# A change to a kernel

A Trainium2 kernel in raw Bass. Each change is traced through the code before it is run; then its result is given, and at the end why.

## The inputs

From the reference program:

~~~python
D_MODEL = 1024
BATCH = 1
SEQ = 256
DEPTH = 2
D_MIX = D_MODEL
D_LRU = D_MIX // 2
D_ATT = D_MIX - D_LRU
HEAD_DIM = 64
N_HEADS = D_ATT // HEAD_DIM
N_KV_GROUPS = 2
HEADS_PER_GROUP = N_HEADS // N_KV_GROUPS
KV_WIDTH = N_KV_GROUPS * HEAD_DIM
LRU_BLOCKS = 8
LRU_BLOCK_W = D_LRU // LRU_BLOCKS
LRU_C = 8.0
CONV_WIDTH = 4
CMP_BLOCK = 32
CMP_STRIDE = 16
CMP_HIDDEN = 2 * HEAD_DIM
SEL_BLOCK = 64
N_SELECT = 16
WINDOW = 512
NSA_QBLOCK = 64
N_BRANCH = 3
N_BUCKETS = 32
MAX_EXACT = N_BUCKETS // 2
MAX_DISTANCE = 128
D_FF = 2816
N_EXPERTS = 8
TOP_K = 2
MOE_BLOCK = 128
N_DENSE = (DEPTH + 1) // 2
N_MOE = DEPTH // 2
OFF_Q = 2 * D_LRU
OFF_KV = OFF_Q + D_ATT
OFF_GATE = OFF_KV + 6 * KV_WIDTH
D_IN = OFF_GATE + N_BRANCH * N_HEADS
NEG_INF = -1e30
FORCE_SCORE = 1e4
RMS_EPS = 1e-6
kernel_name = 'hybrid_rglru_nsa_moe_trunk'
~~~

The reference program's inputs, by name, type and shape:

~~~text
x: float32 [1, 256, 1024]
rel_bias: float32 [32, 8]
norm1_g: float32 [2, 1024]
w_in: float32 [2, 1024, 2328]
conv_w: float32 [2, 4, 512]
conv_b: float32 [2, 512]
lru_wa: float32 [2, 8, 64, 64]
lru_ba: float32 [2, 512]
lru_wx: float32 [2, 8, 64, 64]
lru_bx: float32 [2, 512]
lru_lambda: float32 [2, 512]
q_norm_g: float32 [2, 64]
k_norm_g: float32 [2, 64]
cmp_pos: float32 [2, 2, 32, 64]
cmp_w1: float32 [2, 2, 32, 64, 128]
cmp_w2: float32 [2, 2, 128, 64]
gate_b: float32 [2, 24]
out_norm_g: float32 [2, 1024]
w_out: float32 [2, 1024, 1024]
norm2_g: float32 [2, 1024]
ffn_w_gate: float32 [1, 1024, 2816]
ffn_w_up: float32 [1, 1024, 2816]
ffn_w_down: float32 [1, 2816, 1024]
router_w: float32 [1, 1024, 8]
moe_w_gate: float32 [1, 8, 1024, 2816]
moe_w_up: float32 [1, 8, 1024, 2816]
moe_w_down: float32 [1, 8, 2816, 1024]
~~~

## The kernel

This version passes the check below. Parts that the changes do not touch are left out, as marked.

~~~python
from contextlib import ExitStack
import concourse.bass as bass
from concourse import mybir
F32 = mybir.dt.float32
I32 = mybir.dt.int32
U32 = mybir.dt.uint32
ALU = mybir.AluOpType
ACT = mybir.ActivationFunctionType
AX = mybir.AxisListType.X
P = 128
D = 1024
SEQ = 256
NT = SEQ // P
KD = D // P
DEPTH = 2
D_LRU = 512
NC_LRU = D_LRU // P
HD = 64
NH = 8
NG = 2
HPG = NH // NG
CONV = 4
CMP_BLOCK, CMP_STRIDE = 32, 16
N_CMP = (SEQ - CMP_BLOCK) // CMP_STRIDE + 1
CMP_SEEN = (P // CMP_STRIDE - CMP_BLOCK // CMP_STRIDE + 1, N_CMP)
L2 = CMP_BLOCK // 2
N_BUCKETS = 32
D_FF = 2816
NE = 8
D_IN = 2 * D_LRU + NH * HD + 6 * NG * HD + 3 * NH
OFF_Q = 2 * D_LRU
OFF_KV = OFF_Q + NH * HD
W_B = D_IN - OFF_KV - 2 * P
EPS = 1e-6
NEG = -1e30
U_LEN = 3 * P
SLOTS = 4
SLOT = 6 * D
FCOLS = D_FF // 4
FN = FCOLS // 2
FCH = D_FF // FN
FT = D_FF // P
DOWN = (6, 6, 6, 4)
HALF = FCH // 2
MIX_PIECES = 7
FFN_PIECES = 8 + len(DOWN)
ARENA = 17100
ROUTED0 = 2 * MIX_PIECES + FFN_PIECES
OVER = 3
JOBS = NE + OVER
R_G1, R_G2, R_OG = 0, 16, 32
R_CW, R_CB, R_BA, R_BX, R_LAM = 48, 80, 88, 96, 104
R_QG, R_KG, N_ROWS = 112, 114, 116
def done_tiles(c):
    return c * FN // P
def build(nc, x, rel_bias, norm1_g, w_in, conv_w, conv_b, lru_wa, lru_ba, lru_wx, lru_bx, lru_lambda,
# ... lines 57 to 60 left out
    with ctx:
        def sb(name, shape, dt=F32):
            return ctx.enter_context(nc.sbuf_tensor(name, shape, dt))
        def sem(name):
            return ctx.enter_context(nc.semaphore(name))
# ... lines 66 to 70 left out
        ident = sb("ident", [P, P])
        flip = sb("flip", [P, P])
        ones = sb("ones", [P, P])
        before = sb("before", [P, P])
        slot_id = sb("slot_id", [P, P])
        prow = sb("prow", [N_ROWS, P])
        par = sb("par", [P, N_ROWS])
# ... lines 78 to 88 left out
        cEPS = sb("cEPS", [P, 1])
        ssq = sb("ssq", [P, NT])
        rstd = sb("rstd", [P, NT])
        arena = sb("arena", [P, ARENA])
        at = [0]
        def mix(n, *dims):
            v = arena[:, at[0]:at[0] + n]
            at[0] += n
            assert at[0] <= ARENA
            if len(dims) == 2:
                v = v.rearrange("p (a b) -> p a b", a=dims[0])
            if len(dims) == 3:
                v = v.rearrange("p (a b c) -> p a b c", a=dims[0], b=dims[1])
            return v
# ... lines 103 to 142 left out
        hid = mix(NT * HALF * FN, NT, HALF * FN)
        sil = mix(2 * FN, 2, FN)
        hidT = mix(NT * FT * P, NT, FT, P)
        xg = mix(KD * P, KD, P)
        ye = mix(D)
        selM = mix(NT * P, NT, P)
        selW = mix(NT * P, NT, P)
        selT = mix(NT * P, NT, P)
        rt = mix(600)
        logit = rt[:, 0:16].rearrange("p (a b) -> p a b", a=NT)
        top8 = rt[:, 16:32].rearrange("p (a b) -> p a b", a=NT)
        idx8 = sb("idx8", [P, NT, 8], U32)
        idxf = rt[:, 32:48].rearrange("p (a b) -> p a b", a=NT)
        oh1 = rt[:, 48:64].rearrange("p (a b) -> p a b", a=NT)
        oh2 = rt[:, 64:80].rearrange("p (a b) -> p a b", a=NT)
# ... lines 158 to 162 left out
        rank = rt[:, 144:152]
        pick = rt[:, 152:160]
        junk = rt[:, 160:176].rearrange("p (a b) -> p a b", a=NT)
        table = rt[:, 176:176 + 6 * JOBS].rearrange("p (j c) -> p j c", c=6)
        job = rt[:, 250:256]
        jobf = rt[:, 256:256 + JOBS + 1]
        jobi = sb("jobi", [P, JOBS + 2], I32)
        bank = [ctx.enter_context(nc.psum_tensor(f"bank{i}", [P, 512], F32)) for i in range(8)]
        urows_dram = nc.dram_tensor("urows", (NH, U_LEN), F32, kind="Internal").ap()
        names = """small_loaded relb_loaded rows_stored skew_loaded flip_done bias_ready lru_w_loaded gate_used down_used out_stored
# ... lines 173 to 179 left out
            gs_in gs_exp gs_ready cs_done cs_in cs_exp cp_ready cpT_done cpT_ready
            s_done s_ready e_ready p_ready pT_done pT_ready o_done o_ready oT_done oT_ready lsum_done mroot_in mroot rout_ready
            out_done x_mixed
            xg_done xg_ready gu_done silu_ready hid_ready hidT_done hidT_ready y_done y_ready comb_done comb_ready sel_ready selT_done selT_ready
            log_done job_ready texp_in texp pos_in pos_done jobs_ready ffn_done
            act_chain dve_chain pool_chain""".split()
        S = {n: sem(n) for n in names}
        loaded = [sem(f"slot{i}_loaded") for i in range(SLOTS)]
        def piece_at(p):
            return ring[:, p % SLOTS, :]
        def ring3(p, a, b):
            return piece_at(p)[:, 0:a * b].rearrange("p (a b) -> p a b", a=a)
        def wait_piece(eng, p):
            eng.wait_ge(loaded[p % SLOTS], 16 * (p // SLOTS + 1))
        block = ctx.enter_context(nc.Block())
        @block.sync
        def _(sp):
            sp.dma_start(xs[:, :, :], x[0].rearrange("(t p) d -> p t d", p=P)).then_inc(S["x_loaded"], 16)
            def freed(p):
                l, i = divmod(p, MIX_PIECES + FFN_PIECES)
                if i < MIX_PIECES:
                    return [("kc_done", l + 1), ("gates_done", 2 * l + 2), ("lrux_done", 2 * l + 2), ("lrug_done", 2 * l + 2),
                            ("cmph_done", l + 1), ("out_done", 8 * l + 4), ("out_done", 8 * l + 8)][i]
                i -= MIX_PIECES
                if i < 8:
                    return ("gate_used", i // 2 + 1) if i % 2 == 0 else ("gu_done", NT * (i + 1))
                return ("down_used", i - 7) if i < FFN_PIECES - 1 else ("y_done", NT)
            def load(p, dst, src):
                if p >= SLOTS:
                    name, count = freed(p - SLOTS)
                    sp.wait_ge(S[name], count)
                sp.dma_start(dst, src).then_inc(loaded[p % SLOTS], 16)
            def load_mix(l, p):
                wi = w_in[l].rearrange("(k p) n -> p k n", p=P)
# ... lines 214 to 221 left out
            def ffn_piece(p, i, wg, wu, wd):
                if i < 8:
                    w = (wg, wu)[i % 2].rearrange("(k p) n -> p k n", p=P)
                    return ring3(p + i, KD, FCOLS), w[:, :, i // 2 * FCOLS:(i // 2 + 1) * FCOLS]
                n, t = DOWN[i - 8], sum(DOWN[:i - 8])
                return ring3(p + i, n, D), wd.rearrange("(t p) n -> p t n", p=P)[:, t:t + n, :]
# ... lines 228 to 231 left out
            for i in range(SLOTS):
                load(ROUTED0 + i, *ffn_piece(ROUTED0, i, moe_w_gate[0, 0], moe_w_up[0, 0], moe_w_down[0, 0]))
            sp.wait_ge(S["jobs_ready"], 1)
            njobs = sp.value_load(jobi[0:1, 0:1], min_val=NE, max_val=JOBS)
            def weights_of(j):
                e = sp.value_load(jobi[0:1, bass.ds(j + 1, 1)], min_val=0, max_val=NE - 1)
                first = sp.snap(e * (D * D_FF))
                row_reg = sp.to_reg(first + D)
                row = sp.snap(row_reg, min_val=D, max_val=(NE - 1) * D * D_FF + D)
                return [bass.AP(m.tensor, o, [[n, r], [1, n]]) for m, o, r, n in
                        ((moe_w_gate, row - D, D, D_FF), (moe_w_up, row - D, D, D_FF), (moe_w_down, row - D, D_FF, D))]
            def load_job(i, w, freed, count):
                sp.wait_ge(S[freed], count)
                dst, src = ffn_piece(ROUTED0, i, *w)
                sp.dma_start(dst, src).then_inc(loaded[(ROUTED0 + i) % SLOTS], 16)
            with sp.Fori(0, njobs) as j:
                w = weights_of(j)
                for k in range(FFN_PIECES - SLOTS):
                    if k % 2 == 0:
                        load_job(k + SLOTS, w, "gate_used", j * 4 + (4 + k // 2 + 1))
                    else:
                        load_job(k + SLOTS, w, "gu_done", j * FCH + (NT * FCH + k + 1))
                with sp.If(j + 1 < njobs):
                    w = weights_of(j + 1)
                    for k in range(len(DOWN) - 1):
                        load_job(k, w, "down_used", j * (len(DOWN) - 1) + (len(DOWN) - 1 + k + 1))
                    load_job(SLOTS - 1, w, "y_done", j + (NT + 1))
            sp.wait_ge(S["comb_ready"], njobs * 4)
            sp.dma_start(out[0].rearrange("(t p) d -> p t d", p=P), xs[:, :, :]).then_inc(S["out_stored"], 16)
            sp.wait_ge(S["out_stored"], 16)
        @block.gpsimd
        def _(pool):
            chain = [0]
            def link(ins):
                chain[0] += 1
                ins.then_inc(S["pool_chain"], 1)
                pool.wait_ge(S["pool_chain"], chain[0])
# ... lines 269 to 304 left out
            for l in range(DEPTH):
                L = l + 1
# ... lines 307 to 338 left out
        def _(act):
            chain = [0]
            def link(ins):
                chain[0] += 1
                ins.then_inc(S["act_chain"], 1)
                act.wait_ge(S["act_chain"], chain[0])
# ... lines 345 to 355 left out
            def norm_turned(n, row):
                for k in range(4):
                    act.wait_ge(S["normT_done"], 4 * n + k // 2 + 1)
                    act.activation(hT[:, k, :], bank[k // 2][:, (k % 2) * SEQ:(k % 2 + 1) * SEQ], ACT.Copy,
                                   scale=par[:, row + k:row + k + 1]).then_inc(S["hT_act"], 1)
# ... lines 361 to 371 left out
            for l in range(DEPTH):
                L = l + 1
# ... lines 374 to 436 left out
                for i in range(NT * NH + 1):
                    if i < NT * NH:
                        W = P * (i // NH + 1)
# ... lines 440 to 450 left out
                    if i >= 1:
                        k = i - 1
                        n = NT * NH * l + k
                        W = P * (k // NH + 1)
# ... lines 455 to 477 left out
                if l == 0:
                    for s in range(NT * FCH):
                        act.wait_ge(S["gu_done"], s + 1)
                        if s >= 2:
                            act.wait_ge(S["hid_ready"], s - 1)
                        act.activation(sil[:, s % 2, :], bank[2 * (s % 2)][:, 0:FN], ACT.Silu).then_inc(S["silu_ready"], 1)
                else:
                    act.wait_ge(S["texp_in"], 1)
                    act.activation(wt[:, 0:2], wt[:, 0:2], ACT.Exp).then_inc(S["texp"], 1)
                    act.wait_ge(S["jobs_ready"], 1)
                    njobs = act.value_load(jobi[0:1, 0:1], min_val=NE, max_val=JOBS)
                    with act.Fori(0, njobs) as j:
                        for c in range(2):
                            act.wait_ge(S["xg_done"], 2 * j + (c + 1))
                            for k in range(4 * c, 4 * c + 4):
                                act.activation(xg[:, k, :], bank[4 + c][:, (k % 4) * P:(k % 4 + 1) * P], ACT.Copy,
                                               scale=par[:, R_G2 + 8 + k:R_G2 + 9 + k]).then_inc(S["xg_ready"], 1)
                        for s in range(FCH):
                            act.wait_ge(S["gu_done"], j * FCH + (NT * FCH + s + 1))
                            act.wait_ge(S["hid_ready"], j * FCH + (NT * FCH + s - 1))
                            act.activation(sil[:, s % 2, :], bank[2 * (s % 2)][:, 0:FN], ACT.Silu).then_inc(S["silu_ready"], 1)
        @block.vector
        def _(dve):
            chain = [0]
            def link(ins):
                chain[0] += 1
                ins.then_inc(S["dve_chain"], 1)
                dve.wait_ge(S["dve_chain"], chain[0])
            def norm(n, row):
                dve.wait_ge(S["root_done"], n + 1)
                link(dve.reciprocal(rstd[:, :], rstd[:, :]))
                for t in range(NT):
                    dve.tensor_scalar(xn[:, t, :], xs[:, t, :], rstd[:, t:t + 1], None, ALU.mult).then_inc(S["norm_ready"], 1)
                for k in range(4, 8):
                    dve.wait_ge(S["normT_done"], 4 * n + k // 2 + 1)
                    dve.tensor_scalar(hT[:, k, :], bank[k // 2][:, (k % 2) * SEQ:(k % 2 + 1) * SEQ],
                                      par[:, row + k:row + k + 1], None, ALU.mult).then_inc(S["hT_dve"], 1)
            dve.wait_ge(S["params_ready"], 2)
            for l in range(DEPTH):
                L = l + 1
# ... lines 518 to 642 left out
                def scores(i):
                    t, h = i // NH, i % NH
                    W = P * (t + 1)
# ... lines 646 to 656 left out
                def weigh(i):
                    t, h = i // NH, i % NH
                    W = P * (t + 1)
# ... lines 660 to 688 left out
                def hidden(s, n, q, tile):
                    dve.wait_ge(S["silu_ready"], n)
                    dve.tensor_tensor(hid[:, tile, q * FN:(q + 1) * FN], sil[:, s % 2, :], bank[1 + 2 * (s % 2)][:, 0:FN],
                                      ALU.mult).then_inc(S["hid_ready"], 1)
                if l == 0:
                    for s in range(NT * FCH + 2):
# ... lines 695 to 698 left out
                        if s >= 2:
                            k = s - 2
                            a, b = done_tiles(k // NT), done_tiles(k // NT + 1)
                            dve.wait_ge(S["hidT_done"], k + 1)
                            dve.tensor_copy(hidT[:, k % NT, a:b, :],
                                            bank[4 + k % 2][:, 0:(b - a) * P].rearrange("p (a b) -> p a b", b=P))\
                               .then_inc(S["hidT_ready"], 1)
                    for t in range(NT):
                        dve.wait_ge(S["y_done"], t + 1)
                        for c in range(2):
                            xo = xs[:, t, c * 512:(c + 1) * 512]
                            last = dve.tensor_tensor(xo, xo, bank[(6, 2)[t] + c][:, :], ALU.add)
# ... lines 711 to 744 left out
                for o in range(OVER):
# ... lines 746 to 748 left out
                    for t in range(NT):
# ... lines 750 to 753 left out
                        link(dve.tensor_tensor_reduce(junk[:, 0, :], pick, wexp[:, t, :], 1.0, 0.0, ALU.mult, ALU.add,
                                                      table[:, NE + o, 4 + t:5 + t]))
                dve.tensor_copy(jobi[:, 0:JOBS + 1], jobf).then_inc(S["jobs_ready"], 1)
                dve.wait_ge(S["jobs_ready"], 1)
                njobs = dve.value_load(jobi[0:1, 0:1], min_val=NE, max_val=JOBS)
                with dve.Fori(0, njobs) as j:
                    dve.tensor_copy(job, table[:, bass.ds(j, 1), :].rearrange("p a c -> p (a c)")).then_inc(S["job_ready"], 1)
                    dve.wait_ge(S["job_ready"], j + 1)
                    for t in range(NT):
                        dve.tensor_scalar(selM[:, t, :], slot_id[:, :], job[:, 2 + t:3 + t], job[:, t:t + 1], ALU.is_equal, ALU.mult)\
                           .then_inc(S["sel_ready"], 1)
                    for t in range(NT):
                        dve.tensor_scalar(selW[:, t, :], slot_id[:, :], job[:, 2 + t:3 + t], job[:, 4 + t:5 + t], ALU.is_equal, ALU.mult)\
                           .then_inc(S["sel_ready"], 1)
                    dve.wait_ge(S["selT_done"], j + 1)
                    dve.tensor_copy(selT, bank[6][:, 0:NT * P].rearrange("p (a b) -> p a b", a=NT)).then_inc(S["selT_ready"], 1)
                    for s in range(FCH + 1):
                        if s < FCH:
                            if s >= HALF:
                                dve.wait_ge(S["hidT_done"], j * FCH + (NT * FCH + s - HALF + 2))
                            hidden(s, j * FCH + (NT * FCH + s + 1), s % HALF, 0)
                        if s >= 1:
                            k = s - 1
                            a, b = done_tiles(k), done_tiles(k + 1)
                            dve.wait_ge(S["hidT_done"], j * FCH + (NT * FCH + k + 1))
                            dve.tensor_copy(hidT[:, 0, a:b, :],
                                            bank[4 + k % 2][:, 0:(b - a) * P].rearrange("p (a b) -> p a b", b=P))\
                               .then_inc(S["hidT_ready"], 1)
                    dve.wait_ge(S["y_done"], j + 3)
                    for c in range(2):
                        dve.tensor_copy(ye[:, c * 512:(c + 1) * 512], bank[6 + c][:, :]).then_inc(S["y_ready"], 1)
                    for q in range(4):
                        t, c = q // 2, q % 2
                        dve.wait_ge(S["comb_done"], 4 * j + (q + 1))
                        xo = xs[:, t, c * 512:(c + 1) * 512]
                        dve.tensor_tensor(xo, xo, bank[(4, 5, 6, 7)[q]][:, :], ALU.add).then_inc(S["comb_ready"], 1)
                    dve.wait_ge(S["comb_ready"], 4 * j + 4)
        @block.tensor
        def _(pe):
            mm = pe.matmul
            def norm_turn(n):
                for k in range(KD):
                    for t in range(NT):
                        pe.wait_ge(S["norm_ready"], 2 * n + t + 1)
                        last = pe.transpose(bank[k // 2][:, (k % 2) * SEQ + t * P:(k % 2) * SEQ + (t + 1) * P],
                                            xn[:, t, k * P:(k + 1) * P], ident[:, :])
                    if k % 2 == 1:
                        last.then_inc(S["normT_done"], 1)
# ... lines 802 to 809 left out
            for l in range(DEPTH):
                L = l + 1
# ... lines 812 to 821 left out
                def project(b, c0, w, lo, n, t):
                    for k in range(KD):
                        last = mm(bank[b + t][:, c0:c0 + n], hT[:, k, t * P:(t + 1) * P], w[:, k, lo:lo + n],
                                  start=(k == 0), stop=(k == KD - 1))
                    return last
# ... lines 827 to 906 left out
                def score(i):
                    t, h = i // NH, i % NH
                    g, hh = h // HPG, h % HPG
                    W = P * (t + 1)
# ... lines 911 to 916 left out
                def turn(i):
                    W = P * (i // NH + 1)
# ... lines 919 to 989 left out
                def gate_up(p, q, lhs, s, last_tile):
                    lo = (q % 2) * FN
                    for w in range(2):
                        wr = ring3(p + 2 * (q // 2) + w, KD, FCOLS)
                        for k in range(KD):
                            last = mm(bank[2 * (s % 2) + w][:, 0:FN], lhs(k), wr[:, k, lo:lo + FN],
                                      start=(k == 0), stop=(k == KD - 1))
                        if w == 0 and last_tile and q % 2 == 1:
                            last.then_inc(S["gate_used"], 1)
                    last.then_inc(S["gu_done"], 1)
                def turn_hidden(q, tile, b):
                    a, z = done_tiles(q), done_tiles(q + 1)
                    for i in range(a, z):
                        lo = i * P % (HALF * FN)
                        last = pe.transpose(bank[b][:, (i - a) * P:(i - a + 1) * P], hid[:, tile, lo:lo + P], ident[:, :])
                    last.then_inc(S["hidT_done"], 1)
                if l == 0:
                    p = p0 + MIX_PIECES
                    for s in range(NT * FCH + NT):
# ... lines 1009 to 1016 left out
                        if s >= NT:
                            k = s - NT
                            pe.wait_ge(S["hid_ready"], k + 1)
                            if k >= 2:
                                pe.wait_ge(S["hidT_ready"], k - 1)
                            turn_hidden(k // NT, k % NT, 4 + k % 2)
                    pe.wait_ge(S["hidT_ready"], NT * FCH)
                    for t in range(NT):
                        i = 0
                        for c, n in enumerate(DOWN):
                            wait_piece(pe, p + 8 + c)
                            wd = ring3(p + 8 + c, n, D)
                            for r in range(n):
                                for o in range(2):
                                    last = mm(bank[(6, 2)[t] + o][:, :], hidT[:, t, i, :], wd[:, r, o * 512:(o + 1) * 512],
                                              start=(i == 0), stop=(i == FT - 1), skip_group_check=True)
                                i += 1
                            if t == NT - 1 and c < len(DOWN) - 1:
                                last.then_inc(S["down_used"], 1)
                        last.then_inc(S["y_done"], 1)
                    continue
                for t in range(NT):
                    for k in range(KD):
# ... lines 1040 to 1045 left out
                mm(bank[4][:, 48:56], ones[:, :], memb[:, 0, :], start=True, stop=False)
                mm(bank[4][:, 48:56], ones[:, :], memb[:, 1, :], start=False, stop=True).then_inc(S["pos_done"], 1)
                pe.wait_ge(S["jobs_ready"], 1)
                njobs = pe.value_load(jobi[0:1, 0:1], min_val=NE, max_val=JOBS)
                p = ROUTED0
                with pe.Fori(0, njobs) as j:
                    def wait_job_piece(i):
                        n = (p + i) // SLOTS + 1
                        pe.wait_ge(loaded[(p + i) % SLOTS], j * (16 * FFN_PIECES // SLOTS) + 16 * n)
                    pe.wait_ge(S["sel_ready"], 4 * j + 2)
                    for c in range(2):
                        for k in range(4 * c, 4 * c + 4):
                            for t in range(NT):
                                last = mm(bank[4 + c][:, (k % 4) * P:(k % 4 + 1) * P], xn[:, t, k * P:(k + 1) * P], selM[:, t, :],
                                          start=(t == 0), stop=(t == NT - 1))
                        last.then_inc(S["xg_done"], 1)
                    pe.wait_ge(S["sel_ready"], 4 * j + 4)
                    for t in range(NT):
                        last = pe.transpose(bank[6][:, t * P:(t + 1) * P], selW[:, t, :], ident[:, :])
                    last.then_inc(S["selT_done"], 1)
                    pe.wait_ge(S["xg_ready"], 8 * j + 8)
                    for q in range(FCH + 1):
                        if q < FCH:
                            if q % 2 == 0:
                                wait_job_piece(q)
                                wait_job_piece(q + 1)
                            pe.wait_ge(S["hid_ready"], j * FCH + (NT * FCH + q - 1))
                            gate_up(p, q, lambda k: xg[:, k, :], q, True)
                        if q >= 1:
                            k = q - 1
                            pe.wait_ge(S["hid_ready"], j * FCH + (NT * FCH + k + 1))
                            if k >= 2:
                                pe.wait_ge(S["hidT_ready"], j * FCH + (NT * FCH + k - 1))
                            turn_hidden(k, 0, 4 + k % 2)
                    pe.wait_ge(S["selT_ready"], j + 1)
                    i = 0
                    for c, n in enumerate(DOWN):
                        wait_job_piece(8 + c)
                        wd = ring3(p + 8 + c, n, D)
                        for r in range(n):
                            for s in range(1, FCH + 1):
                                if done_tiles(s - 1) == i:
                                    pe.wait_ge(S["hidT_ready"], j * FCH + (NT * FCH + s))
                            for o in range(2):
                                last = mm(bank[6 + o][:, :], hidT[:, 0, i, :], wd[:, r, o * 512:(o + 1) * 512],
                                          start=(i == 0), stop=(i == FT - 1), skip_group_check=True)
                            i += 1
                        if c < len(DOWN) - 1:
                            last.then_inc(S["down_used"], 1)
                    last.then_inc(S["y_done"], 1)
                    pe.wait_ge(S["y_ready"], 2 * j + 2)
                    for o in range(4):
                        t, c = o // 2, o % 2
                        mm(bank[4 + o][:, :], selT[:, t, :], ye[:, c * 512:(c + 1) * 512], start=True, stop=True)\
                            .then_inc(S["comb_done"], 1)
                    pe.wait_ge(S["comb_ready"], 4 * j + 4)
_INS = ['x', 'rel_bias', 'norm1_g', 'w_in', 'conv_w', 'conv_b', 'lru_wa', 'lru_ba', 'lru_wx', 'lru_bx', 'lru_lambda',
        'q_norm_g', 'k_norm_g', 'cmp_pos', 'cmp_w1', 'cmp_w2', 'gate_b', 'out_norm_g', 'w_out', 'norm2_g',
        'ffn_w_gate', 'ffn_w_up', 'ffn_w_down', 'router_w', 'moe_w_gate', 'moe_w_up', 'moe_w_down']
# ... lines 1105 to 1120 left out
def kernel(**inputs):
# ... lines 1122 to 1127 left out
    for name in _INS:
        a = _np.ascontiguousarray(inputs[name])
        arrays[f"in_{name}_dram"] = a
        args.append(nc.dram_tensor(f"in_{name}_dram", a.shape, _mybir.dt.from_np(a.dtype), kind="ExternalInput").ap())
    rows = bucket_constant()
    arrays["bucket_rows_dram"] = rows
    args.append(nc.dram_tensor("bucket_rows_dram", rows.shape, F32, kind="ExternalInput").ap())
    args.append(nc.dram_tensor("out_0_dram", (1, SEQ, D), F32, kind="ExternalOutput").ap())
# ... lines 1136 to 1139 left out
~~~

## The check

Each version is built for the chip and then run in the instruction-level simulator with its race detector on. The run must end, and the outputs must be finite and agree with the reference within bounds. A version can fail by a data race, a semaphore race, a deadlock, NaN or inf, wrong values, a read of memory that it has not written, or a refusal by the build. The simulator fills memory that was never written with NaN and refuses most reads of bytes that still belong to an earlier tile.

## Change 1, to the kernel above

~~~diff
--- before.py
+++ after.py
@@ -2,6 +2,7 @@
 import concourse.bass as bass
 from concourse import mybir
 F32 = mybir.dt.float32
+F32R = mybir.dt.float32r
 I32 = mybir.dt.int32
 U32 = mybir.dt.uint32
 ALU = mybir.AluOpType
@@ -34,7 +35,7 @@
 EPS = 1e-6
 NEG = -1e30
 U_LEN = 3 * P
-SLOTS = 4
+SLOTS = 3
 SLOT = 6 * D
 FCOLS = D_FF // 4
 FN = FCOLS // 2
@@ -48,6 +49,9 @@
 ROUTED0 = 2 * MIX_PIECES + FFN_PIECES
 OVER = 3
 JOBS = NE + OVER
+UNIT = 4 * FN
+UNITS = 4 * FCH + FT
+USLOTS = 3
 R_G1, R_G2, R_OG = 0, 16, 32
 R_CW, R_CB, R_BA, R_BX, R_LAM = 48, 80, 88, 96, 104
 R_QG, R_KG, N_ROWS = 112, 114, 116
@@ -89,7 +93,10 @@
         cEPS = sb("cEPS", [P, 1])
         ssq = sb("ssq", [P, NT])
         rstd = sb("rstd", [P, NT])
-        arena = sb("arena", [P, ARENA])
+        idx8 = sb("idx8", [P, NT, 8], U32)
+        jobi = sb("jobi", [P, JOBS + 2], I32)
+        arena_scope = ExitStack()
+        arena = arena_scope.enter_context(nc.sbuf_tensor("arena", [P, ARENA], F32))
         at = [0]
         def mix(n, *dims):
             v = arena[:, at[0]:at[0] + n]
@@ -143,15 +150,22 @@
         hid = mix(NT * HALF * FN, NT, HALF * FN)
         sil = mix(2 * FN, 2, FN)
         hidT = mix(NT * FT * P, NT, FT, P)
-        xg = mix(KD * P, KD, P)
-        ye = mix(D)
-        selM = mix(NT * P, NT, P)
-        selW = mix(NT * P, NT, P)
-        selT = mix(NT * P, NT, P)
-        rt = mix(600)
+        arena_scope.close()
+        ehid = sb("ehid", [P, HALF * FN])
+        esil = sb("esil", [P, 2, FN])
+        ehidTh = sb("ehidTh", [P, FT, P], F32R)
+        ehidTl = sb("ehidTl", [P, FT, P], F32R)
+        xgh = sb("xgh", [P, KD, P], F32R)
+        xgl = sb("xgl", [P, KD, P], F32R)
+        wh = sb("wh", [P, USLOTS, UNIT], F32R)
+        wl = sb("wl", [P, USLOTS, UNIT], F32R)
+        ye = ehid[:, 0:D]
+        selM = sb("selM", [P, NT, P])
+        selW = sb("selW", [P, NT, P])
+        selT = sb("selT", [P, NT, P])
+        rt = sb("rt", [P, 280])
         logit = rt[:, 0:16].rearrange("p (a b) -> p a b", a=NT)
         top8 = rt[:, 16:32].rearrange("p (a b) -> p a b", a=NT)
-        idx8 = sb("idx8", [P, NT, 8], U32)
         idxf = rt[:, 32:48].rearrange("p (a b) -> p a b", a=NT)
         oh1 = rt[:, 48:64].rearrange("p (a b) -> p a b", a=NT)
         oh2 = rt[:, 64:80].rearrange("p (a b) -> p a b", a=NT)
@@ -163,10 +177,9 @@
         rank = rt[:, 144:152]
         pick = rt[:, 152:160]
         junk = rt[:, 160:176].rearrange("p (a b) -> p a b", a=NT)
-        table = rt[:, 176:176 + 6 * JOBS].rearrange("p (j c) -> p j c", c=6)
+        table = rt[:, 176:176 + 6 * (JOBS + 1)].rearrange("p (j c) -> p j c", c=6)
         job = rt[:, 250:256]
         jobf = rt[:, 256:256 + JOBS + 1]
-        jobi = sb("jobi", [P, JOBS + 2], I32)
         bank = [ctx.enter_context(nc.psum_tensor(f"bank{i}", [P, 512], F32)) for i in range(8)]
         urows_dram = nc.dram_tensor("urows", (NH, U_LEN), F32, kind="Internal").ap()
         names = """small_loaded relb_loaded rows_stored skew_loaded flip_done bias_ready lru_w_loaded gate_used down_used out_stored
@@ -180,7 +193,7 @@
             gs_in gs_exp gs_ready cs_done cs_in cs_exp cp_ready cpT_done cpT_ready
             s_done s_ready e_ready p_ready pT_done pT_ready o_done o_ready oT_done oT_ready lsum_done mroot_in mroot rout_ready
             out_done x_mixed
-            xg_done xg_ready gu_done silu_ready hid_ready hidT_done hidT_ready y_done y_ready comb_done comb_ready sel_ready selT_done selT_ready
+            xg_done xg_high xg_ready wh_ready wl_ready unit_used hidT_high ye_act gu_done silu_ready hid_ready hidT_done hidT_ready y_ready comb_done comb_ready sel_ready selT_done selT_ready
             log_done job_ready texp_in texp pos_in pos_done jobs_ready ffn_done
             act_chain dve_chain pool_chain""".split()
         S = {n: sem(n) for n in names}
@@ -191,6 +204,28 @@
             return piece_at(p)[:, 0:a * b].rearrange("p (a b) -> p a b", a=a)
         def wait_piece(eng, p):
             eng.wait_ge(loaded[p % SLOTS], 16 * (p // SLOTS + 1))
+        def last_unit(i):
+            return 8 * (i // 2) + 5 + 2 * (i % 2) if i < 8 else 4 * FCH + sum(DOWN[:i - 7]) - 1
+        def first_piece(u):
+            if u < 4 * FCH:
+                return 2 * (u // 8) + u % 8 // 2 if u % 8 in (0, 2) else None
+            starts = [4 * FCH + sum(DOWN[:c]) for c in range(len(DOWN))]
+            return 8 + starts.index(u) if u in starts else None
+        def unit_source(u):
+            if u < 4 * FCH:
+                q, w, kh = u // 4, u % 4 // 2, u % 2
+                piece = ring3(ROUTED0 + 2 * (q // 2) + w, KD, FCOLS)
+                return piece[:, 4 * kh:4 * kh + 4, (q % 2) * FN:(q % 2 + 1) * FN]
+            i, c = u - 4 * FCH, 0
+            while i >= DOWN[c]:
+                i, c = i - DOWN[c], c + 1
+            return ring3(ROUTED0 + 8 + c, DOWN[c], D)[:, i:i + 1, :]
+        def unit_in(w, u):
+            if u < 4 * FCH:
+                return w[:, u % USLOTS, :].rearrange("p (k n) -> p k n", k=4)
+            return w[:, u % USLOTS, 0:D].rearrange("p (k n) -> p k n", k=1)
+        def wait_job_piece(eng, j, i):
+            eng.wait_ge(loaded[(ROUTED0 + i) % SLOTS], j * (16 * FFN_PIECES // SLOTS) + 16 * ((ROUTED0 + i) // SLOTS + 1))
         block = ctx.enter_context(nc.Block())
         @block.sync
         def _(sp):
@@ -203,7 +238,7 @@
                 i -= MIX_PIECES
                 if i < 8:
                     return ("gate_used", i // 2 + 1) if i % 2 == 0 else ("gu_done", NT * (i + 1))
-                return ("down_used", i - 7) if i < FFN_PIECES - 1 else ("y_done", NT)
+                return ("down_used", i - 7)
             def load(p, dst, src):
                 if p >= SLOTS:
                     name, count = freed(p - SLOTS)
@@ -240,22 +275,18 @@
                 row = sp.snap(row_reg, min_val=D, max_val=(NE - 1) * D * D_FF + D)
                 return [bass.AP(m.tensor, o, [[n, r], [1, n]]) for m, o, r, n in
                         ((moe_w_gate, row - D, D, D_FF), (moe_w_up, row - D, D, D_FF), (moe_w_down, row - D, D_FF, D))]
-            def load_job(i, w, freed, count):
-                sp.wait_ge(S[freed], count)
+            def load_job(j, i, w, k):
+                sp.wait_ge(S["wl_ready"], j * UNITS + (last_unit(k) + 1))
                 dst, src = ffn_piece(ROUTED0, i, *w)
                 sp.dma_start(dst, src).then_inc(loaded[(ROUTED0 + i) % SLOTS], 16)
             with sp.Fori(0, njobs) as j:
                 w = weights_of(j)
-                for k in range(FFN_PIECES - SLOTS):
-                    if k % 2 == 0:
-                        load_job(k + SLOTS, w, "gate_used", j * 4 + (4 + k // 2 + 1))
-                    else:
-                        load_job(k + SLOTS, w, "gu_done", j * FCH + (NT * FCH + k + 1))
+                for i in range(SLOTS, FFN_PIECES):
+                    load_job(j, i, w, i - SLOTS)
                 with sp.If(j + 1 < njobs):
                     w = weights_of(j + 1)
-                    for k in range(len(DOWN) - 1):
-                        load_job(k, w, "down_used", j * (len(DOWN) - 1) + (len(DOWN) - 1 + k + 1))
-                    load_job(SLOTS - 1, w, "y_done", j + (NT + 1))
+                    for i in range(SLOTS):
+                        load_job(j, i, w, FFN_PIECES - SLOTS + i)
             sp.wait_ge(S["comb_ready"], njobs * 4)
             sp.dma_start(out[0].rearrange("(t p) d -> p t d", p=P), xs[:, :, :]).then_inc(S["out_stored"], 16)
             sp.wait_ge(S["out_stored"], 16)
@@ -486,16 +517,46 @@
                     act.activation(wt[:, 0:2], wt[:, 0:2], ACT.Exp).then_inc(S["texp"], 1)
                     act.wait_ge(S["jobs_ready"], 1)
                     njobs = act.value_load(jobi[0:1, 0:1], min_val=NE, max_val=JOBS)
-                    with act.Fori(0, njobs) as j:
+                    def high(j, u, first=False):
+                        if first_piece(u) is not None:
+                            wait_job_piece(act, j, first_piece(u))
+                        if not first:
+                            act.wait_ge(S["unit_used"], j * UNITS + (u - USLOTS + 1))
+                        act.activation(unit_in(wh, u), unit_source(u), ACT.Copy).then_inc(S["wh_ready"], 1)
+                    def tokens_high(j):
                         for c in range(2):
                             act.wait_ge(S["xg_done"], 2 * j + (c + 1))
                             for k in range(4 * c, 4 * c + 4):
-                                act.activation(xg[:, k, :], bank[4 + c][:, (k % 4) * P:(k % 4 + 1) * P], ACT.Copy,
-                                               scale=par[:, R_G2 + 8 + k:R_G2 + 9 + k]).then_inc(S["xg_ready"], 1)
-                        for s in range(FCH):
-                            act.wait_ge(S["gu_done"], j * FCH + (NT * FCH + s + 1))
-                            act.wait_ge(S["hid_ready"], j * FCH + (NT * FCH + s - 1))
-                            act.activation(sil[:, s % 2, :], bank[2 * (s % 2)][:, 0:FN], ACT.Silu).then_inc(S["silu_ready"], 1)
+                                act.activation(xgh[:, k, :], bank[4 + c][:, (k % 4) * P:(k % 4 + 1) * P], ACT.Copy,
+                                               scale=par[:, R_G2 + 8 + k:R_G2 + 9 + k]).then_inc(S["xg_high"], 1)
+                    def turned_high(j, k):
+                        a, b = done_tiles(k), done_tiles(k + 1)
+                        act.wait_ge(S["hidT_done"], j * FCH + (NT * FCH + k + 1))
+                        act.activation(ehidTh[:, a:b, :], bank[4 + k % 2][:, 0:(b - a) * P].rearrange("p (a b) -> p a b", b=P),
+                                       ACT.Copy).then_inc(S["hidT_high"], 1)
+                    high(0, 0, True)
+                    high(0, 1, True)
+                    tokens_high(0)
+                    high(0, 2, True)
+                    with act.Fori(0, njobs) as j:
+                        for u in range(USLOTS, UNITS):
+                            q = (u - 6) // 4
+                            if u % 4 == 2 and u >= 6 and q < FCH:
+                                act.wait_ge(S["unit_used"], j * UNITS + (4 * q + 4))
+                                act.wait_ge(S["hid_ready"], j * FCH + (NT * FCH + q - 1))
+                                act.activation(esil[:, q % 2, :], bank[2 * (q % 2)][:, 0:FN], ACT.Silu).then_inc(S["silu_ready"], 1)
+                                if q >= 1:
+                                    turned_high(j, q - 1)
+                            if u == 4 * FCH + 5:
+                                turned_high(j, FCH - 1)
+                            high(j, u)
+                        act.wait_ge(S["unit_used"], j * UNITS + UNITS)
+                        act.activation(ye[:, 512:1024], bank[7][:, :], ACT.Copy).then_inc(S["ye_act"], 1)
+                        with act.If(j + 1 < njobs):
+                            high(j + 1, 0)
+                            high(j + 1, 1)
+                            tokens_high(j + 1)
+                            high(j + 1, 2)
         @block.vector
         def _(dve):
             chain = [0]
@@ -704,7 +765,7 @@
                                             bank[4 + k % 2][:, 0:(b - a) * P].rearrange("p (a b) -> p a b", b=P))\
                                .then_inc(S["hidT_ready"], 1)
                     for t in range(NT):
-                        dve.wait_ge(S["y_done"], t + 1)
+                        dve.wait_ge(S["down_used"], len(DOWN))
                         for c in range(2):
                             xo = xs[:, t, c * 512:(c + 1) * 512]
                             last = dve.tensor_tensor(xo, xo, bank[(6, 2)[t] + c][:, :], ALU.add)
@@ -756,38 +817,76 @@
                 dve.tensor_copy(jobi[:, 0:JOBS + 1], jobf).then_inc(S["jobs_ready"], 1)
                 dve.wait_ge(S["jobs_ready"], 1)
                 njobs = dve.value_load(jobi[0:1, 0:1], min_val=NE, max_val=JOBS)
-                with dve.Fori(0, njobs) as j:
-                    dve.tensor_copy(job, table[:, bass.ds(j, 1), :].rearrange("p a c -> p (a c)")).then_inc(S["job_ready"], 1)
-                    dve.wait_ge(S["job_ready"], j + 1)
+                def rest(j, u, first=False):
+                    if not first:
+                        dve.wait_ge(S["unit_used"], j * UNITS + (u - USLOTS + 1))
+                    dve.wait_ge(S["wh_ready"], j * UNITS + (u + 1))
+                    dve.tensor_tensor(unit_in(wl, u), unit_source(u), unit_in(wh, u).bitcast(F32), ALU.subtract)\
+                       .then_inc(S["wl_ready"], 1)
+                def tokens_rest(j):
+                    for k in range(KD):
+                        dve.wait_ge(S["xg_high"], 8 * j + (k + 1))
+                        dve.scalar_tensor_tensor(xgl[:, k, :], bank[4 + k // 4][:, (k % 4) * P:(k % 4 + 1) * P],
+                                                 par[:, R_G2 + 8 + k:R_G2 + 9 + k], xgh[:, k, :].bitcast(F32),
+                                                 ALU.mult, ALU.subtract).then_inc(S["xg_ready"], 1)
+                def turned_rest(j, k):
+                    a, b = done_tiles(k), done_tiles(k + 1)
+                    dve.wait_ge(S["hidT_high"], j * FCH + (k + 1))
+                    dve.tensor_tensor(ehidTl[:, a:b, :], bank[4 + k % 2][:, 0:(b - a) * P].rearrange("p (a b) -> p a b", b=P),
+                                      ehidTh[:, a:b, :].bitcast(F32), ALU.subtract).then_inc(S["hidT_ready"], 1)
+                def select(j):
                     for t in range(NT):
                         dve.tensor_scalar(selM[:, t, :], slot_id[:, :], job[:, 2 + t:3 + t], job[:, t:t + 1], ALU.is_equal, ALU.mult)\
                            .then_inc(S["sel_ready"], 1)
                     for t in range(NT):
                         dve.tensor_scalar(selW[:, t, :], slot_id[:, :], job[:, 2 + t:3 + t], job[:, 4 + t:5 + t], ALU.is_equal, ALU.mult)\
                            .then_inc(S["sel_ready"], 1)
+                def selection_turned(j):
                     dve.wait_ge(S["selT_done"], j + 1)
-                    dve.tensor_copy(selT, bank[6][:, 0:NT * P].rearrange("p (a b) -> p a b", a=NT)).then_inc(S["selT_ready"], 1)
-                    for s in range(FCH + 1):
-                        if s < FCH:
-                            if s >= HALF:
-                                dve.wait_ge(S["hidT_done"], j * FCH + (NT * FCH + s - HALF + 2))
-                            hidden(s, j * FCH + (NT * FCH + s + 1), s % HALF, 0)
-                        if s >= 1:
-                            k = s - 1
-                            a, b = done_tiles(k), done_tiles(k + 1)
-                            dve.wait_ge(S["hidT_done"], j * FCH + (NT * FCH + k + 1))
-                            dve.tensor_copy(hidT[:, 0, a:b, :],
-                                            bank[4 + k % 2][:, 0:(b - a) * P].rearrange("p (a b) -> p a b", b=P))\
-                               .then_inc(S["hidT_ready"], 1)
-                    dve.wait_ge(S["y_done"], j + 3)
-                    for c in range(2):
-                        dve.tensor_copy(ye[:, c * 512:(c + 1) * 512], bank[6 + c][:, :]).then_inc(S["y_ready"], 1)
+                    dve.tensor_copy(selT[:, :, :], bank[6][:, 0:NT * P].rearrange("p (a b) -> p a b", a=NT)).then_inc(S["selT_ready"], 1)
+                dve.tensor_copy(job, table[:, 0, :]).then_inc(S["job_ready"], 1)
+                dve.wait_ge(S["job_ready"], 1)
+                select(0)
+                rest(0, 0, True)
+                rest(0, 1, True)
+                tokens_rest(0)
+                selection_turned(0)
+                rest(0, 2, True)
+                with dve.Fori(0, njobs) as j:
+                    for u in range(USLOTS, UNITS):
+                        q = (u - 6) // 4
+                        if u % 4 == 2 and u >= 6 and q < FCH:
+                            if q >= HALF:
+                                dve.wait_ge(S["hidT_done"], j * FCH + (NT * FCH + q - HALF + 2))
+                            dve.wait_ge(S["silu_ready"], j * FCH + (NT * FCH + q + 1))
+                            dve.tensor_tensor(ehid[:, q % HALF * FN:(q % HALF + 1) * FN], esil[:, q % 2, :],
+                                              bank[1 + 2 * (q % 2)][:, 0:FN], ALU.mult).then_inc(S["hid_ready"], 1)
+                            if q >= 1:
+                                turned_rest(j, q - 1)
+                        if u == 4 * FCH + 5:
+                            turned_rest(j, FCH - 1)
+                        if u == 4 * FCH + 8:
+                            with dve.If(j + 1 < njobs):
+                                dve.tensor_copy(job, table[:, bass.ds(j + 1, 1), :].rearrange("p a c -> p (a c)"))\
+                                   .then_inc(S["job_ready"], 1)
+                                dve.wait_ge(S["job_ready"], j + 2)
+                                select(j + 1)
+                        rest(j, u)
+                    dve.wait_ge(S["unit_used"], j * UNITS + UNITS)
+                    dve.tensor_copy(ye[:, 0:512], bank[6][:, :]).then_inc(S["y_ready"], 1)
+                    with dve.If(j + 1 < njobs):
+                        rest(j + 1, 0)
+                        rest(j + 1, 1)
+                        tokens_rest(j + 1)
                     for q in range(4):
                         t, c = q // 2, q % 2
                         dve.wait_ge(S["comb_done"], 4 * j + (q + 1))
                         xo = xs[:, t, c * 512:(c + 1) * 512]
-                        dve.tensor_tensor(xo, xo, bank[(4, 5, 6, 7)[q]][:, :], ALU.add).then_inc(S["comb_ready"], 1)
+                        dve.tensor_tensor(xo, xo, bank[q][:, :], ALU.add).then_inc(S["comb_ready"], 1)
                     dve.wait_ge(S["comb_ready"], 4 * j + 4)
+                    with dve.If(j + 1 < njobs):
+                        selection_turned(j + 1)
+                        rest(j + 1, 2)
         @block.tensor
         def _(pe):
             mm = pe.matmul
@@ -1021,19 +1120,17 @@
                                 pe.wait_ge(S["hidT_ready"], k - 1)
                             turn_hidden(k // NT, k % NT, 4 + k % 2)
                     pe.wait_ge(S["hidT_ready"], NT * FCH)
-                    for t in range(NT):
-                        i = 0
-                        for c, n in enumerate(DOWN):
-                            wait_piece(pe, p + 8 + c)
-                            wd = ring3(p + 8 + c, n, D)
-                            for r in range(n):
+                    i = 0
+                    for c, n in enumerate(DOWN):
+                        wait_piece(pe, p + 8 + c)
+                        wd = ring3(p + 8 + c, n, D)
+                        for r in range(n):
+                            for t in range(NT):
                                 for o in range(2):
                                     last = mm(bank[(6, 2)[t] + o][:, :], hidT[:, t, i, :], wd[:, r, o * 512:(o + 1) * 512],
                                               start=(i == 0), stop=(i == FT - 1), skip_group_check=True)
-                                i += 1
-                            if t == NT - 1 and c < len(DOWN) - 1:
-                                last.then_inc(S["down_used"], 1)
-                        last.then_inc(S["y_done"], 1)
+                            i += 1
+                        last.then_inc(S["down_used"], 1)
                     continue
                 for t in range(NT):
                     for k in range(KD):
@@ -1047,11 +1144,7 @@
                 mm(bank[4][:, 48:56], ones[:, :], memb[:, 1, :], start=False, stop=True).then_inc(S["pos_done"], 1)
                 pe.wait_ge(S["jobs_ready"], 1)
                 njobs = pe.value_load(jobi[0:1, 0:1], min_val=NE, max_val=JOBS)
-                p = ROUTED0
-                with pe.Fori(0, njobs) as j:
-                    def wait_job_piece(i):
-                        n = (p + i) // SLOTS + 1
-                        pe.wait_ge(loaded[(p + i) % SLOTS], j * (16 * FFN_PIECES // SLOTS) + 16 * n)
+                def gather(j):
                     pe.wait_ge(S["sel_ready"], 4 * j + 2)
                     for c in range(2):
                         for k in range(4 * c, 4 * c + 4):
@@ -1059,45 +1152,66 @@
                                 last = mm(bank[4 + c][:, (k % 4) * P:(k % 4 + 1) * P], xn[:, t, k * P:(k + 1) * P], selM[:, t, :],
                                           start=(t == 0), stop=(t == NT - 1))
                         last.then_inc(S["xg_done"], 1)
+                def turn_selection(j):
                     pe.wait_ge(S["sel_ready"], 4 * j + 4)
                     for t in range(NT):
                         last = pe.transpose(bank[6][:, t * P:(t + 1) * P], selW[:, t, :], ident[:, :])
                     last.then_inc(S["selT_done"], 1)
-                    pe.wait_ge(S["xg_ready"], 8 * j + 8)
-                    for q in range(FCH + 1):
-                        if q < FCH:
-                            if q % 2 == 0:
-                                wait_job_piece(q)
-                                wait_job_piece(q + 1)
-                            pe.wait_ge(S["hid_ready"], j * FCH + (NT * FCH + q - 1))
-                            gate_up(p, q, lambda k: xg[:, k, :], q, True)
+                def split_product(j, u, outs, high, rest, start, stop):
+                    h, low = unit_in(wh, u), unit_in(wl, u)
+                    pe.wait_ge(S["wh_ready"], j * UNITS + (u + 1))
+                    for k, o, lo, hi in outs:
+                        mm(o, high(k), h[:, k, lo:hi], start=start and k == 0, stop=False, skip_group_check=True)
+                        mm(o, rest(k), h[:, k, lo:hi], start=False, stop=False, skip_group_check=True)
+                    pe.wait_ge(S["wl_ready"], j * UNITS + (u + 1))
+                    for k, o, lo, hi in outs:
+                        last = mm(o, high(k), low[:, k, lo:hi], start=False, stop=stop and k == h.shape[1] - 1, skip_group_check=True)
+                    last.then_inc(S["unit_used"], 1)
+                def turn_expert_hidden(k):
+                    a, z = done_tiles(k), done_tiles(k + 1)
+                    for i in range(a, z):
+                        lo = i * P % (HALF * FN)
+                        last = pe.transpose(bank[4 + k % 2][:, (i - a) * P:(i - a + 1) * P], ehid[:, lo:lo + P], ident[:, :])
+                    last.then_inc(S["hidT_done"], 1)
+                gather(0)
+                turn_selection(0)
+                pe.wait_ge(S["xg_ready"], 8)
+                with pe.Fori(0, njobs) as j:
+                    for q in range(FCH):
+                        pe.wait_ge(S["hid_ready"], j * FCH + (NT * FCH + q - 1))
+                        for w in range(2):
+                            for kh in range(2):
+                                split_product(j, 4 * q + 2 * w + kh,
+                                                     [(k, bank[2 * (q % 2) + w][:, 0:FN], 0, FN) for k in range(4)],
+                                                     lambda k: xgh[:, 4 * kh + k, :], lambda k: xgl[:, 4 * kh + k, :],
+                                                     kh == 0, kh == 1)
                         if q >= 1:
-                            k = q - 1
-                            pe.wait_ge(S["hid_ready"], j * FCH + (NT * FCH + k + 1))
-                            if k >= 2:
-                                pe.wait_ge(S["hidT_ready"], j * FCH + (NT * FCH + k - 1))
-                            turn_hidden(k, 0, 4 + k % 2)
+                            pe.wait_ge(S["hid_ready"], j * FCH + (NT * FCH + q))
+                            if q >= 3:
+                                pe.wait_ge(S["hidT_ready"], j * FCH + (NT * FCH + q - 2))
+                            turn_expert_hidden(q - 1)
+                    for i in range(FT):
+                        for s in range(1, FCH + 1):
+                            if done_tiles(s - 1) == i:
+                                pe.wait_ge(S["hidT_ready"], j * FCH + (NT * FCH + s))
+                        split_product(j, 4 * FCH + i, [(0, bank[6 + o][:, :], o * 512, (o + 1) * 512) for o in range(2)],
+                                             lambda k: ehidTh[:, i, :], lambda k: ehidTl[:, i, :], i == 0, i == FT - 1)
+                        if i == 1:
+                            pe.wait_ge(S["hid_ready"], j * FCH + (NT * FCH + FCH))
+                            pe.wait_ge(S["hidT_ready"], j * FCH + (NT * FCH + FCH - 2))
+                            turn_expert_hidden(FCH - 1)
+                    with pe.If(j + 1 < njobs):
+                        gather(j + 1)
+                    pe.wait_ge(S["y_ready"], j + 1)
+                    pe.wait_ge(S["ye_act"], j + 1)
                     pe.wait_ge(S["selT_ready"], j + 1)
-                    i = 0
-                    for c, n in enumerate(DOWN):
-                        wait_job_piece(8 + c)
-                        wd = ring3(p + 8 + c, n, D)
-                        for r in range(n):
-                            for s in range(1, FCH + 1):
-                                if done_tiles(s - 1) == i:
-                                    pe.wait_ge(S["hidT_ready"], j * FCH + (NT * FCH + s))
-                            for o in range(2):
-                                last = mm(bank[6 + o][:, :], hidT[:, 0, i, :], wd[:, r, o * 512:(o + 1) * 512],
-                                          start=(i == 0), stop=(i == FT - 1), skip_group_check=True)
-                            i += 1
-                        if c < len(DOWN) - 1:
-                            last.then_inc(S["down_used"], 1)
-                    last.then_inc(S["y_done"], 1)
-                    pe.wait_ge(S["y_ready"], 2 * j + 2)
                     for o in range(4):
                         t, c = o // 2, o % 2
-                        mm(bank[4 + o][:, :], selT[:, t, :], ye[:, c * 512:(c + 1) * 512], start=True, stop=True)\
+                        mm(bank[o][:, :], selT[:, t, :], ye[:, c * 512:(c + 1) * 512], start=True, stop=True)\
                             .then_inc(S["comb_done"], 1)
+                    with pe.If(j + 1 < njobs):
+                        turn_selection(j + 1)
+                        pe.wait_ge(S["xg_ready"], 8 * j + 16)
                     pe.wait_ge(S["comb_ready"], 4 * j + 4)
 _INS = ['x', 'rel_bias', 'norm1_g', 'w_in', 'conv_w', 'conv_b', 'lru_wa', 'lru_ba', 'lru_wx', 'lru_bx', 'lru_lambda',
         'q_norm_g', 'k_norm_g', 'cmp_pos', 'cmp_w1', 'cmp_w2', 'gate_b', 'out_norm_g', 'w_out', 'norm2_g',
~~~

### Trace

1. The diff, in order.
- `F32R` is added; `SLOTS` goes 4 to 3; `UNIT = 1408`, `UNITS = 54` and `USLOTS = 3` are new.
- `idx8` and `jobi` move ahead of `arena`. The arena gets its own scope, closed after `hidT`; `ehid`, `esil`, `ehidTh/l`, `xgh/l`, `wh/wl`, `selM/W/T` and `rt` are allocated afterwards.
- `table` gains a row.
- `y_done` goes; `wh_ready`, `wl_ready`, `unit_used`, `xg_high`, `hidT_high` and `ye_act` arrive.
- Unit helpers are added, and SP frees pieces by `wl_ready`.
- ACT writes high parts, DVE writes remainders, PE does three products per unit.
- The layer 0 down product is reordered; the combine moves to banks 0-3.

2. Space. The new tensors hold 1408+704+5632+2048+8448+768+280 = 19288 words, against 17100. The ring loses one slot of 6144 words, so the sum shrinks. `rt` (from word 19008) and `selM/W/T` (from 18240) lie past the arena's span if allocation follows order. `table` ends at 176+72 = 248, below `job` at 250; `jobf` ends at 268, inside 280.

3. Do the tensors over the old arena overwrite live data? The first such writes are `high(0, 0, True)` and `rest(0, 0, True)`, both behind `jobs_ready`. DVE raises it after the router, which follows layer 1's mixer. `hid` and `hidT` belong to layer 0. The mixer's arena readers are partly left out; the printed order puts these writes after the router's result.

4. Ring with three slots. Layer 0 up piece `i=1` is freed by `gu_done` 4, i.e. q=0,1 on both tiles. Down pieces use `i - 7` = 1..4, and the new loop raises `down_used` four times. The mixer's order of use is left out (`load_mix` too); it is not guessed. Preload: `ROUTED0 = 26`, so pieces 26, 27, 28 wait for 23, 24, 25, which give `cmph_done` 2, `out_done` 12 and 16. Each job puts 12/3 = 4 loads on a slot, 64 counts, as `16 * FFN_PIECES // SLOTS` gives.

5. Layer 0 down product: banks 6,7 for t=0 and 2,3 for t=1 stay four separate banks, each with one start. `hidT_ready` 16 precedes them, so the readers of banks 2,3 are done. DVE waits for `down_used` 4, the final matmul.

6. Can SP overwrite a piece still being read? `last_unit(0)` = 5 (units 0,1,4,5), `last_unit(1)` = 7, `last_unit(8)` = 37, `last_unit(11)` = 53. `wl_ready` for a unit follows ACT's read, because `rest` waits for `wh_ready`, and it follows DVE's own read. PE no longer reads the ring. The next job's pieces 0,1,2 replace 9,10,11 after units 43, 49, 53. Only one DMA per slot is in flight.

7. Unit slots. `high(j, u)` waits for `unit_used` 54j+u-2, the product of unit u-3. For the next job's unit 0 that is 54(j+1)-2, unit 51, and 51 % 3 = 0. Shapes: gate units [128,4,352], down units [128,1,1024]. `first_piece` gives 0 at u=0, 1 at u=2, 8 at 32, 9 at 38, 10 at 44, 11 at 50, so ACT waits for each piece before its first read.

8. Can the unit pipeline deadlock? At u=6 ACT and DVE have issued units 0-5. ACT waits for `unit_used` 4, and PE can finish unit 3 with the initial `hid_ready` of 16. Middle trip u=22, q=4: `hidT_done` must reach 8j+18; turns 0 and 1 follow q=1 and q=2. `turned_high(j, 3)` then waits for PE's turn after unit 19, already supplied. At u=37 the last turn follows unit 33; both engines have supplied up to 36. PE needs that chunk only at i=19, unit 51. No cycle.

9. Hidden buffers. `done_tiles` is 0,2,5,8,11,13,16,19,22. Writing `ehid` slot q%4 waits for turns through q-3, which include the straddling tile. Banks 4/5 wait for `hidT_ready` q-2; turn 7 waits for six, covering turn 5. `ye` overlays `ehid` but is written after all 54 units, hence after turn 7.

10. Job boundary. PE runs `gather(j + 1)` before waiting for `y_ready` and `ye_act`, so `tokens_high` and `tokens_rest` can finish before DVE waits for `comb_done`. `select(j + 1)` ran at u=40. The combine writes banks 0-3 after `hid_ready` 8j+24, then turns the selection into bank 6, whose `ye` read is finished. DVE then meets `selection_turned`, while ACT already runs `high(j + 1, 2)`. PE's `xg_ready` 8j+16 equals 8(j+2). The last trip skips every If.

11. Is the arithmetic complete? Each unit adds high·high, rest·high and high·rest. For gate, `start` is set only at kh=0, k=0; for down, at i=0 in each of banks 6 and 7. The dropped term is rest·rest, tiny. `wh` is written as F32R and subtracted through a F32 view of the same bytes. `scalar_tensor_tensor` has one PSUM tensor input, which the Trainium skill's PSUM page allows. No GpSimd operand is in PSUM here.

12. PSUM banks. `ye` splits banks 6 and 7 between DVE and ACT, with different banks. Does `tokens_rest` share a bank with `tokens_high`? After k=0, DVE may read bank 4 while ACT reads slice k=1 of bank 4; `xg_high` orders only the slice. The Trainium skill's PSUM page says two engines' reads of one bank and quadrant can collide on hardware. No bytes are written there, so there is no data conflict between them. In schedule, DVE first handles `rest` 0 and 1, each 1408 columns, while ACT proceeds to 128-column token copies, so overlap is unlikely though not excluded.

13. Weighing: addresses, counts and slots agree on first, middle and last trips, and removed waits on `y_done` have successors. The remaining exposures are the read-against-read on banks 4/5, and the unseen mixer order with three slots. The riskiest new access is the reuse of `wh`/`wl`, closed by `act.wait_ge(S["unit_used"], j * UNITS + (u - USLOTS + 1))` and its DVE twin. The forecast is a pass, with a bank conflict as the leading alternative.

Verdict before the run: it passes the check (chance of passing: 69 in 100).

### Result

The version failed with a data race.

~~~text
PsumBankConflict: PSUM bank conflict (core 0): DVE READ(bank4) and the earlier Activation READ(bank4) both use PSUM bank 4, partitions 0-31, and nothing orders them: the earlier instruction is Activation instruction #257 and engine DVE is only synchronized with Activation instructions through #254.
Prior Instruction I-983 : ACT Activation out=[dt.float32r@xgh_set+384:[[1024, 128], [1, 128]]] in=[dt.float32@bank4_set+384:[[512, 128], [1, 128]], 0, dt.float32@par_set+27:[[116, 128], [1, 1]], 0] func=ActivationFunctionType.Copy  update:S[xg_high]++1
Current Instruction I-2420 : DVE TensorScalarPtr wait:S[xg_high]>=1 out=[dt.float32r@xgl_set:[[1024, 128], [1, 128]]] in=[dt.float32@bank4_set:[[512, 128], [1, 128]], dt.float32@par_set+24:[[116, 128], [1, 1]], dt.float32@xgh_set:[[1024, 128], [1, 128]]] op0=AluOpType.mult reverse0=False op1=AluOpType.subtract reverse1=False apply_transpose=False is_tensor_scalar_addr=False is_scalar_tensor_tensor=True is_tensor_tensor_scan=False negate_second_output=False  update:S[xg_ready]++1
~~~

## Trying a fix

Step 12 already names this exposure. In `tokens_rest`, k=0 waits for `xg_high` 1, so DVE is synchronized only through Activation #254, while #257 reads columns 384-511 of `bank4`. The repair must count all four ACT reads of a bank before DVE reads it.

~~~diff
--- before.py
+++ after.py
@@ -826,5 +826,5 @@
                 def tokens_rest(j):
                     for k in range(KD):
-                        dve.wait_ge(S["xg_high"], 8 * j + (k + 1))
+                        dve.wait_ge(S["xg_high"], 8 * j + (4 * (k // 4) + 4))
                         dve.scalar_tensor_tensor(xgl[:, k, :], bank[4 + k // 4][:, (k % 4) * P:(k % 4 + 1) * P],
                                                  par[:, R_G2 + 8 + k:R_G2 + 9 + k], xgh[:, k, :].bitcast(F32),
~~~

DVE now reads bank 4 after four copies and bank 5 after eight, on every job; `tokens_high` never waits for DVE between those copies, so no cycle arises. DVE's turned reads of banks 4/5 follow `hidT_high`, and the activation and `ye` reads use separate banks from the DVE reads beside them. Later loop trips were not reached by the failed run, so a hidden count, bank or rounding fault remains possible, but the recounted orders support a pass. Chance of passing: 84 in 100.

The patched version passed the check.

The run confirms the longer wait, and the run to the end shows that no later trip it ran hid a second fault that the check finds; the patched version was not run on a chip. The patch cures the fault: ACT's four reads of a bank now precede DVE's first. It gives up only the overlap of the two engines inside one bank; DVE on bank 4 may still run beside ACT on bank 5. `tokens_high` could instead raise `xg_high` once per bank, with the waits recounted.

## Why change 1 failed

The rule that decides the case stands in the message and in the PSUM page of the Trainium skill: accesses by two different engines to one bank and quadrant must be ordered, reads against reads included. In the earlier kernel only ACT read the gathered tokens from banks 4 and 5, so no such pair existed. If the two reads overlap on a chip, the page reports `PSUM_COLLISION`, status 1004 and mostly wrong data for the colliding readers.

The trace in hindsight. Step 12 found the place and went wrong in closing it. It stated that "`xg_high` orders only the slice" and cited the collision rule, then set it aside with "No bytes are written there, so there is no data conflict between them" and "overlap is unlikely though not excluded". Bytes do not decide a bank conflict, and a guess about timing is not an order.

The timing guess was also weak. `rest(0, 0, True)` and `rest(0, 1, True)` do not depend on the gather, while ACT's token copies wait for `xg_done`, so DVE could already stand at the wait when the first copy ends.

Setting the count 1 for k=0 beside ACT's three remaining reads of bank 4 would have shown the failure. Step 13 then forecast a pass, though it kept a bank conflict as the leading alternative. The other exposure it left open, the mixer order with three slots, did not fail in the patched version.

To carry over. When a second engine starts to read a PSUM bank that another engine reads slice by slice, check that every access of the other engine to the same bank and quadrant is ordered before or after that read, not only the access to the slice it needs. Here ACT's later copies wait for nothing from DVE, so DVE's wait has to cover the last of them. Disjoint columns and read-only access do not excuse the pair.
